# A change to a kernel

A Trainium2 kernel in raw Bass. Each change is traced through the code before it is run; then its result is given, and at the end why.

## The inputs

From the reference program:

~~~python
D_MODEL = 1024
BATCH = 1
SEQ = 1024
DEPTH = 1
PLE_DIM = 256
EPS = 1e-6
HG_HEADS = 4
HG_DK = 128
HG_DV = 128
HG_WIDTH = HG_HEADS * HG_DK
HG_CHUNK = 64
RET_HEADS = 4
RET_DK = 128
RET_DV = 256
RET_QK_WIDTH = RET_HEADS * RET_DK
RET_V_WIDTH = RET_HEADS * RET_DV
RET_CHUNK = 128
ROPE_BASE = 10000.0
IN_SPLITS = [HG_WIDTH, HG_WIDTH, HG_WIDTH, HG_WIDTH,
             RET_QK_WIDTH, RET_QK_WIDTH, RET_V_WIDTH, RET_V_WIDTH,
             D_MODEL, D_MODEL]
IN_TOTAL = sum(IN_SPLITS)
N_GROUPS = 4
EXPERTS_PER_GROUP = 8
N_EXPERTS = N_GROUPS * EXPERTS_PER_GROUP
TOP_K_IN_GROUP = 2
D_EXPERT = 256
kernel_name = 'hybrid_hgrn2_retention_hmoe_block'
_drawn_inputs = setup_inputs
def setup_inputs(seed: int = 0) -> dict:
    key = jax.random.key(seed)
    ks = jax.random.split(key, 24)
    f32 = jnp.float32
    def nrm(k, shape, fan):
        return jax.random.normal(k, shape, f32) * (fan ** -0.5)
    def gain(k, shape):
        return 1.0 + 0.02 * jax.random.normal(k, shape, f32)
    return {
        'x': jax.random.normal(ks[0], (BATCH, SEQ, D_MODEL), f32),
        'p': jax.random.normal(ks[1], (DEPTH, BATCH, SEQ, PLE_DIM), f32),
        'mix_norm': gain(ks[2], (DEPTH, D_MODEL)),
        'w_in': nrm(ks[3], (DEPTH, D_MODEL, IN_TOTAL), D_MODEL),
        'hg_lb_logits': 0.5 * jax.random.normal(ks[4], (DEPTH + 1, HG_WIDTH), f32),
        'hg_norm': gain(ks[5], (DEPTH, HG_DV)),
        'ret_norm': gain(ks[6], (DEPTH, RET_DV)),
        'w_branch_a': nrm(ks[7], (DEPTH, HG_WIDTH, D_MODEL), HG_WIDTH),
        'w_branch_b': nrm(ks[8], (DEPTH, RET_V_WIDTH, D_MODEL), RET_V_WIDTH),
        'w_out': nrm(ks[9], (DEPTH, D_MODEL, D_MODEL), D_MODEL),
        'ffn_norm': gain(ks[10], (DEPTH, D_MODEL)),
        'w_router_group': nrm(ks[11], (DEPTH, D_MODEL, N_GROUPS), D_MODEL),
        'b_router_group': 0.01 * jax.random.normal(ks[12], (DEPTH, N_GROUPS), f32),
        'w_router_expert': nrm(ks[13], (DEPTH, D_MODEL, N_EXPERTS), D_MODEL),
        'b_router_expert': 0.01 * jax.random.normal(ks[14], (DEPTH, N_EXPERTS), f32),
        'w_expert_gate': nrm(ks[15], (DEPTH, N_EXPERTS, D_MODEL, D_EXPERT), D_MODEL),
        'w_expert_up': nrm(ks[16], (DEPTH, N_EXPERTS, D_MODEL, D_EXPERT), D_MODEL),
        'w_expert_down': nrm(ks[17], (DEPTH, N_EXPERTS, D_EXPERT, D_MODEL), D_EXPERT),
        'ple_norm': gain(ks[18], (DEPTH, D_MODEL)),
        'w_ple_gate': nrm(ks[19], (DEPTH, D_MODEL, D_MODEL), D_MODEL),
        'w_ple_proj': nrm(ks[20], (DEPTH, PLE_DIM, D_MODEL), PLE_DIM),
        'final_norm': gain(ks[21], (D_MODEL,)),
    }
def setup_inputs(seed=0):
    import zlib
    import numpy as np
    out = dict(_drawn_inputs(seed))
    spreads = {}
    factors = {'hg_norm': 10.97,
     'ret_norm': 11.892,
     'b_router_group': 6.343,
     'b_router_expert': 14.468,
     'ple_norm': 64.0,
     'final_norm': 7.563,
     'ffn_norm': 3.167}
    for name, (base, spread) in spreads.items():
        noise = np.random.default_rng([zlib.crc32(name.encode()), seed]).standard_normal(out[name].shape)
        drawn = base * np.exp(spread * noise) if base else spread * noise
        out[name] = __import__('jax').numpy.asarray(drawn.astype(out[name].dtype))
    for name, factor in factors.items():
        out[name] = (out[name] * factor).astype(out[name].dtype)
    return out
~~~

## The kernel

This version passes the check below. Parts that the changes do not touch are left out, as marked.

~~~python
from contextlib import ExitStack
import numpy as np
import concourse.bass as bass
import concourse.mybir as mybir
F32 = mybir.dt.float32
F32R = mybir.dt.float32r
I32 = mybir.dt.int32
ALU = mybir.AluOpType
ACT = mybir.ActivationFunctionType
AX = mybir.AxisListType
P = 128
S = 1024
D = 1024
KT = D // P
TT = S // P
HALF = 512
EPS = 1e-6
HG_HEADS, HG_DK, HG_DV = 4, 128, 128
HG_CHUNK = 64
HG_NC = S // HG_CHUNK
RET_HEADS, RET_DK, RET_DV = 4, 128, 256
HG_W = HG_HEADS * HG_DV
RET_QK = RET_HEADS * RET_DK
RET_V = RET_HEADS * RET_DV
VW = HG_W + RET_V
HEADS = HG_HEADS + RET_HEADS
# ... lines 27 to 37 left out
DE = 256
PAIRS = 2 * S
# ... lines 40 to 54 left out
    def __init__(self, eng, sem, base=0):
        self.eng, self.sem, self.base, self.n = eng, sem, base, 0
# ... lines 57 to 60 left out
    def wait(self, n=None):
# ... lines 62 to 72 left out
def at(i, n):
    return isinstance(i, int) and i == n
# ... lines 75 to 81 left out
class Memory:
# ... lines 83 to 98 left out
    def sem(self, name):
        self.sems.append(self.nc.alloc_semaphore(f"{self.stage}_{name}"))
        return self.sems[-1]
    def block(self):
        return self.ctx.enter_context(self.nc.Block())
def three_passes(nc, out, parts):
    n = len(parts)
    for k, (sh, sl, mh, ml) in enumerate(parts):
# ... lines 107 to 126 left out
    def load(self, sp, i, u, src, kt=KT):
# ... lines 128 to 141 left out
def normalised_values(nc, dram, kept):
    W, BLOCKS, QUARTERS = 512, (HI, RV, RV + 512), 4
    KQ = KT // QUARTERS
    with Memory(nc, "vals") as m:
# ... lines 146 to 154 left out
        sums = m.ps("sums", [P, 4, W])
# ... lines 156 to 159 left out
        step_hi_ok, step_lo_ok = m.sem("step_hi_ok"), m.sem("step_lo_ok")
        summed, mean_ok, rooted, rstd_ok = m.sem("summed"), m.sem("mean_ok"), m.sem("rooted"), m.sem("rstd_ok")
# ... lines 162 to 174 stand in the diff
        @block.sync
        def _(sp):
# ... lines 177 to 195 left out
            for u, src in enumerate(first_weights(dram, "hgrn")):
                sp.dma_start(ring_raw[:, u], src).then_inc(kept["asked"]["hgrn"][u], 16)
            sp.wait_ge(full, TT)
            for n in range(QUARTERS):
                load_w(2, n)
        @block.scalar
        def _(act):
            def weights(b, n):
                act.wait_ge(w_in[n], 16 * (b + 1))
                if b == 2:
                    act.wait_ge(full, TT)
# ... lines 207 to 226 left out
            def store(b, t):
                act.wait_ge(full, group(b, t) + 1)
# ... lines 229 to 261 left out
        @block.vector
        def _(dve):
# ... lines 264 to 268 left out
            def scale(t):
# ... lines 270 to 273 left out
                nc.vector.reciprocal(stat[:, 3, t:t + 1], stat[:, 2, t:t + 1]).then_inc(rstd_ok, 1)
                dve.wait_ge(rstd_ok, t + 1)
# ... lines 276 to 295 left out
            def store(b, t):
                dve.wait_ge(full, group(b, t) + 1)
# ... lines 298 to 326 left out
        @block.tensor
        def _(pe):
# ... lines 329 to 336 left out
            def products(b, t, halfway=None):
# ... lines 338 to 355 left out
                mm.then_inc(full, 1)
# ... lines 357 to 365 left out
def first_weights(dram, stage):
    w_in = dram["w_in"].rearrange("(k p) c -> p k c", p=P)
    cols = {"hgrn": (HF, HQ), "reten": (RQ + P, RK + P), "gate": (HGATE + 2 * P, HGATE + 3 * P)}[stage]
    return [w_in[:, :, c:c + P] for c in cols]
def project_block(nc, pe, ring, kept, i, u, sums, per_done, halves=(0, 1)):
    pe.wait_ge(ring.lo_ok, 2 * i + u + 1)
    for half in halves:
        cols = slice(half * HALF, (half + 1) * HALF)
        mm = three_passes(nc, sums[:, half, :],
                          [(ring.hi[:, u, k, :], ring.lo[:, u, k, :], kept["hT_hi"][:, k, cols],
                            kept["hT_lo"][:, k, cols]) for k in range(KT)])
    if 1 in halves:
        mm.then_inc(per_done, 1)
def hgrn_heads(nc, dram, kept):
# ... lines 380 to 382 left out
    with Memory(nc, "hgrn") as m:
        raw, swapped, copied, swap_ok = kept["raw"], kept["swapped"], kept["copied"], kept["swap_ok"]
        sig_z, sig_minus_z, sig_q = raw[:, 0], raw[:, 1], m.sb("sig_q", [P, S])
        f, q = m.sb("f", [P, S]), m.sb("q", [P, S])
        Q, K, totals = m.sb("q_scaled", [P, 2, S]), m.sb("k_scaled", [P, 2, S]), m.sb("totals", [P, 2, S])
# ... lines 388 to 391 left out
        logits = m.sb("logits", [P, 2, HG_HEADS])
        lb = m.sb("lb", [P, 4, HG_HEADS])
        tick = m.sb("tick", [P, NL + 1])
        ticked = m.sem("ticked")
        sums = kept["sums"]
        pairs = m.ps("pairs", [P, 2, TT, HG_CHUNK])
        turned = [m.ps("turned0", [P, 4, P]), m.ps("turned1", [P, 4, P])]
        consts, bound_d, bound, zeroed = m.sem("consts"), m.sem("bound_d"), m.sem("bound"), m.sem("zeroed")
        projected, sig, f_ok, k_ok = m.sem("projected"), m.sem("sig"), m.sem("f_ok"), m.sem("k_ok")
# ... lines 401 to 404 left out
        out_ok, out_stored = m.sem("out_ok"), m.sem("out_stored")
        ring = Ring(nc, m, KT, P, projected, slots=kept["weight_slots"], asked=kept["asked"]["hgrn"],
                    split=kept["hgrn_split"])
# ... lines 408 to 416 stand in the diff
            if i == HG_HEADS - 1:
                return kv[0][half]
            return sums[:, 1, half].rearrange("p (t v) -> p t v", v=P)
        def total(i, h):
            start = S - 2 * S // h
            return f[:] if h == 1 else totals[:, i % 2, start:start + S // h]
# ... lines 423 to 425 left out
        def halves(t, h):
            v = t.rearrange("p (n two h) -> p n two h", two=2, h=h)
# ... lines 428 to 433 stand in the diff
                ring.load(sp, i, 0, w_in[:, :, HF + i * HG_DK:HF + (i + 1) * HG_DK])
                ring.load(sp, i, 1, w_in[:, :, HQ + i * HG_DK:HQ + (i + 1) * HG_DK])
            ring.load(sp, HG_HEADS, 0, w_in[:, :, RK:RK + RET_DK])
            ring.load(sp, HG_HEADS, 1, w_in[:, :, RQ:RQ + RET_DK])
            ring.ask(sp, 2 * HG_HEADS + 2, first_weights(dram, "reten"), kept["asked"]["reten"])
            exchange_halves(sp, raw, swapped, copied, swap_ok, 0)
        @block.scalar
        def _(act):
# ... lines 442 to 445 left out
            def gates_z(i):
                act.wait_ge(projected, 2 * i + 1)
# ... lines 448 to 456 left out
            def gates_q(i):
                act.wait_ge(projected, 2 * i + 2)
# ... lines 459 to 461 left out
            def retention_hi(u):
                act.wait_ge(kept["asked"]["reten"][u], 16)
                act.wait_ge(projected, 2 * HG_HEADS + u + 1)
                nc.scalar.copy(ring.hi[:, u], ring.raw[:, u]).then_inc(kept["reten_split"][0], 1)
            def retention_copy(u):
                act.wait_ge(projected, 2 * HG_HEADS + u + 1)
# ... lines 468 to 472 left out
            for i in range(HG_HEADS):
                if i + 1 < HG_HEADS:
                    gates_z(i + 1)
                if i + 2 <= HG_HEADS:
                    ring.split_hi(act, i + 2, 0)
                if i + 1 == HG_HEADS:
# ... lines 479 to 483 left out
                if i + 1 < HG_HEADS:
                    gates_q(i + 1)
                if i + 2 <= HG_HEADS:
                    ring.split_hi(act, i + 2, 1)
                if i + 1 == HG_HEADS:
                    retention_copy(1)
                    retention_hi(1)
                for half in range(2):
                    act.wait_ge(out_ok, 2 * i + half + 1)
                    nc.scalar.copy(values[:, 4 * half:4 * half + 4, i * HG_DV:(i + 1) * HG_DV],
# ... lines 494 to 499 stand in the diff
            dve.wait_ge(consts, 32)
            nc.vector.tensor_tensor(lb[:, 0, :], logits[:, 0, :], logits[:, 1, :], ALU.subtract).then_inc(bound_d, 1)
            dve.wait_ge(zeroed, 3)
# ... lines 503 to 530 left out
            def mask(i, n):
# ... lines 532 to 535 left out
                if i and n == 0:
                    dve.wait_ge(out_ok, 2 * i)
                nc.vector.tensor_copy(tick[:, level:level + 1], lb[:, 3, 0:1]).then_inc(ticked, 1)
                nc.vector.copy_predicated(scores[:], bc(masks[:, level, :], 1, TT), pairs[:, n % 2]).then_inc(masked, 1)
            def states(i, g):
# ... lines 541 to 543 left out
                if i and g == 0:
                    dve.wait_ge(out_ok, 2 * i)
# ... lines 546 to 560 left out
            for i in range(HG_HEADS):
# ... lines 562 to 570 left out
                if i + 1 < HG_HEADS:
                    block_totals(i + 1)
                if i + 2 <= HG_HEADS:
# ... lines 574 to 576 left out
                if i + 1 < HG_HEADS:
# ... lines 578 to 580 left out
        @block.tensor
        def _(pe):
            def piece(i, u, n, steps=(0, 1, 2, 3)):
                half, part = PIECES[n]
                if n == 0 and steps[0] == 0:
# ... lines 586 to 590 left out
                    if i >= 2 and u == 0:
                        pe.wait_ge(out_stored, 2 * (i - 1))
# ... lines 593 to 600 left out
                if n == len(PIECES) - 1 and steps[-1] == 3:
                    mm.then_inc(projected, 1)
# ... lines 603 to 640 left out
            def output(i, half):
                if half == 0:
                    if i + 1 < HG_HEADS:
# ... lines 644 to 657 left out
                mm.then_inc(out_ok, 1)
# ... lines 659 to 661 left out
            pe.wait_ge(zeroed, 3)
            for i in range(HG_HEADS):
# ... lines 664 to 692 left out
def retention_heads(nc, dram, kept):
    NC = TT
    with Memory(nc, "reten") as m:
        SUMS = TT // RET_HEADS
# ... lines 697 to 699 left out
        rot = m.sb("rot", [P, 2, S])
        q_in = m.sb("q_in", [P, S])
# ... lines 702 to 704 left out
        cos, sin = m.sb("cos", [P, S]), m.sb("sin", [P, S])
        intra = m.sb("intra", [P, RET_HEADS, P])
        inter = m.sb("inter", [P, RET_HEADS, P])
        to_state = m.sb("to_state", [P, RET_HEADS])
        decay = m.sb("decay", [P, RET_HEADS])
        sums = kept["sums"]
# ... lines 711 to 714 left out
        consts, zeroed = m.sem("consts"), m.sem("zeroed")
        T_bufs = [Board(nc, kept["start"]).pair(f"T_buf{n}", 197 + 2 * n, [P, HALF]) for n in range(4)]
        T_sum, T_hi_ok, T_lo_ok, T_out = m.sem("T_sum"), m.sem("T_hi_ok"), m.sem("T_lo_ok"), [m.sem(f"T_out{n}") for n in range(4)]
        projected = m.sem("projected")
# ... lines 719 to 722 left out
        out_ok, out_stored = m.sem("out_ok"), m.sem("out_stored")
        squared, reduced = m.sem("squared"), m.sem("reduced")
        means, rooted, rstd_ok = m.sem("means"), m.sem("rooted"), kept["rstd_ok"]
        ring = Ring(nc, m, KT, P, projected, slots=kept["weight_slots"], asked=kept["asked"]["reten"],
                    split=kept["reten_split"])
# ... lines 728 to 734 stand in the diff
            parts = [(values[:, t, 0:HG_W], mean[:, t, 0:HG_HEADS], HG_DV) for t in range(SUMS * i, SUMS * i + SUMS)]
            if i:
                col = HG_W + (i - 1) * RET_DV
                parts += [(values[:, 2 * g:2 * g + 2, col:col + RET_DV], mean[:, 2 * g:2 * g + 2, HG_HEADS + i - 1], RET_DV)
                          for g in range(4)]
            return parts
        def T_high(act, i, n):
            at, buf, out = {1: (3, 2, 48 * i), 2: (5, 2, 48 * i + 16), 4: (7, 2, 48 * i + 32), 3: (10, 1, 32 * i + 16)}[n]
            act.wait_ge(T_sum, 10 * i + at)
            if out:
                act.wait_ge(T_out[buf], out)
            if n != 3 and (n != 1 or i):
                act.wait_ge(T_lo_ok, 4 * i + T_ORDER.index(n))
            nc.scalar.copy(T_bufs[buf][1][:], T_bufs[T_AT[n]][0][:]).then_inc(T_hi_ok, 1)
        def T_store(sp, i, n):
            nth, hi_at, lo_at = T_ORDER.index(n), (1 if n == 3 else 2), T_AT[n]
            for part, buf, ready in ((0, hi_at, T_hi_ok), (1, lo_at, T_lo_ok)):
                sp.wait_ge(ready, 4 * i + nth + 1)
                sp.dma_start(dram["quarter_sums"][n - 1, part, :, i, :], T_bufs[buf][1][:].bitcast(F32)).then_inc(T_out[buf], 16)
        T_ORDER = (1, 2, 4, 3)
        T_AT = {1: 0, 2: 1, 4: 3, 3: 0}
        def parts_before(i):
# ... lines 757 to 762 stand in the diff
            T_store(sp, 0, 1)
            T_store(sp, 0, 2)
            def head(i):
# ... lines 766 to 768 left out
                if i + 2 == RET_HEADS:
                    ring.load(sp, i + 1, 0, w_in[:, :, HGATE:HGATE + P])
                    ring.load(sp, i + 1, 1, w_in[:, :, HGATE + P:HGATE + 2 * P])
                if i + 2 < RET_HEADS:
                    ring.load(sp, i + 1, 0, w_in[:, :, RQ + (i + 2) * RET_DK:RQ + (i + 3) * RET_DK])
                    ring.load(sp, i + 1, 1, w_in[:, :, RK + (i + 2) * RET_DK:RK + (i + 3) * RET_DK])
                if i + 1 == RET_HEADS:
                    ring.ask(sp, 2 * RET_HEADS, first_weights(dram, "gate"), kept["asked"]["gate"])
                for n in T_ORDER if i else T_ORDER[2:]:
                    T_store(sp, i, n)
            for i in range(RET_HEADS):
                head(i)
            for buf, stores in enumerate((2, 2, 3, 1)):
                sp.wait_ge(T_out[buf], 16 * stores * RET_HEADS)
        @block.scalar
        def _(act):
            def copies(i, u):
                act.wait_ge(rot_ok, 2 * i)
                act.wait_ge(swap_ok, 32 * i)
                act.wait_ge(projected, 2 * i + u - 1)
                nc.scalar.copy(raw[:, u, :], sums[:, u].rearrange("p a b -> p (a b)")).then_inc(copied, 1)
            def head(i):
# ... lines 791 to 798 left out
                for n, (src, _, _) in enumerate(parts_of(i), parts_before(i)):
                    if n >= 2:
                        act.wait_ge(reduced, n - 1)
                    if n == parts_before(i) + SUMS:
                        act.wait_ge(out_stored, 4 * i)
# ... lines 804 to 810 left out
                for u in range(2):
                    if i + 1 < RET_HEADS:
                        copies(i + 1, u)
                        if i + 2 <= RET_HEADS:
                            ring.split_hi(act, i + 1, u)
                    else:
                        act.wait_ge(kept["asked"]["gate"][u], 16)
                        act.wait_ge(projected, 2 * RET_HEADS - 1 + u)
# ... lines 819 to 821 left out
                            T_high(act, i, n)
                if i + 1 == RET_HEADS:
# ... lines 824 to 829 stand in the diff
            for i in range(RET_HEADS):
                head(i)
# ... lines 832 to 837 stand in the diff
                dve.wait_ge(copied, 2 * i + 2)
                nc.vector.tensor_tensor(rot[:], raw[:], bc(cos[:], 1, 2), ALU.mult).then_inc(parts, 1)
# ... lines 840 to 845 left out
            def head(i):
# ... lines 847 to 865 left out
                def T_low(n):
                    dve.wait_ge(T_hi_ok, 4 * i + T_ORDER.index(n) + 1)
                    buf = T_AT[n]
                    nc.vector.tensor_tensor(T_bufs[buf][1][:], T_bufs[buf][0][:],
                                            T_bufs[1 if n == 3 else 2][1][:].bitcast(F32), ALU.subtract).then_inc(T_lo_ok, 1)
                def T_begin():
                    if i:
                        dve.wait_ge(T_out[0], 32 * i)
                    T_make(3, 0, (B12[0], B11[0], ALU.subtract), (B12[1], ALU.add), (B11[1], ALU.subtract))
                    if i:
                        dve.wait_ge(T_out[1], 32 * i)
                    T_make(5, 1, (B22[0], T_bufs[0][0][:], ALU.subtract), (B22[1], ALU.add))
                def T_middle():
                    T_low(1)
                    if i:
                        dve.wait_ge(T_out[3], 16 * i)
                    T_make(7, 3, (B21[0], T_bufs[1][0][:], ALU.subtract), (B21[1], ALU.add))
                def T_third():
                    if i:
                        T_low(2)
                    dve.wait_ge(T_out[0], 32 * i + 16)
# ... lines 887 to 892 left out
                def reduce():
                    for n, (_, sums_at, width) in enumerate(parts_of(i), parts_before(i)):
# ... lines 895 to 904 left out
                if i:
                    dve.wait_ge(out_ok, 4 * i)
# ... lines 907 to 915 left out
                if i + 1 == RET_HEADS:
                    dve.wait_ge(reduced, parts_before(RET_HEADS))
                    for cols, width in ((slice(0, HG_HEADS), HG_DV), (slice(HG_HEADS, HEADS - 1), RET_DV)):
# ... lines 919 to 922 left out
                if i + 1 < RET_HEADS:
# ... lines 924 to 931 left out
                if i + 1 < RET_HEADS:
                    by_cos(i + 1)
                states(2)
                if i + 1 < RET_HEADS:
                    ring.split_lo(dve, i + 1, 1)
                states(3)
                if i + 1 < RET_HEADS:
                    by_sin(i + 1)
                else:
# ... lines 941 to 945 left out
                    nc.vector.reciprocal(rstd[:, :, 0:HEADS - 1], root[:]).then_inc(rstd_ok, 1)
            for i in range(RET_HEADS):
                head(i)
        @block.tensor
        def _(pe):
            def project(i, u, halves=(0, 1)):
                if 0 in halves:
                    pe.wait_ge(copied, 2 if i == 1 else 2 * i - 1 + u)
                project_block(nc, pe, ring, kept, i - 1, u, sums[:, u], projected, halves)
            def chunk(t, c):
                return t[:, c * P:(c + 1) * P]
            def v_of(i, c):
# ... lines 958 to 963 stand in the diff
                    elif i:
                        pe.wait_ge(out_stored, 4 * i)
# ... lines 966 to 986 left out
                def output(g):
                    if g >= 2 or (i and g == 0):
                        pe.wait_ge(out_stored, 4 * i + g - 1)
# ... lines 990 to 996 left out
                    mm.then_inc(out_ok, 1)
# ... lines 998 to 1003 stand in the diff
                pair(0)
# ... lines 1005 to 1015 left out
                output(1)
# ... lines 1017 to 1023 stand in the diff
    NJ = VW // P
    HG_BLOCKS = HG_W // P
    PLAIN, PARTS, SLOTS_W = 4, 7, 4
    GATED = (NJ - PLAIN) // 2
    COUPLES = GATED + KT
    with Memory(nc, "gate") as m:
        values, y_hi, y_lo, ident = kept["values"], kept["y_hi"], kept["y_lo"], kept["ident"]
        hT_hi, hT_lo = kept["hT_hi"], kept["hT_lo"]
        rstd, rstd_ok = kept["rstd"], kept["rstd_ok"]
        board = Board(nc, kept["start"])
        T_AT = {2: 136, 1: 152, 3: 168, 4: 184}
# ... lines 1035 to 1041 stand in the diff
        hold = kept["hold"]
        staged = kept["staged"]
        product_1, product_5, with_sixth, with_seventh = (hold[:, n] for n in range(4))
        sums = kept["sums"]
        turned = m.ps("turned", [P, 2, TT, P])
        consts = m.sem("consts")
# ... lines 1048 to 1054 stand in the diff
        used, held, combined, table_there = m.sem("used"), m.sem("held"), m.sem("combined"), m.sem("table_there")
        ring = Ring(nc, m, KT, P, projected, slots=kept["weight_slots"], asked=kept["asked"]["gate"],
                    split=kept["gate_split"])
# ... lines 1058 to 1064 stand in the diff
            return HGATE + t * P if t < HG_BLOCKS else RGATE + (t - HG_BLOCKS) * P
        def couple_cols(p):
            if p < GATED:
                return gate_col(PLAIN + 2 * p), gate_col(PLAIN + 2 * p + 1)
# ... lines 1069 to 1081 left out
            return [part[:] for part in T_parts[n]]
        def bank(i):
# ... lines 1084 to 1096 stand in the diff
                sp.wait_ge(silu_ok, PLAIN + 2 * p + 2)
                sp.dma_start(dram["sigs"][p - GATED], staged).then_inc(sig_out, 16)
            def load(p):
                for u, col in enumerate(couple_cols(p)):
                    if p:
                        sp.wait_ge(w_lo_ok, PARTS * (p - 1) + 6 + u)
                    else:
# ... lines 1104 to 1109 stand in the diff
                for part in range(2):
                    sp.dma_start(T_parts[n][part][:].bitcast(F32), dram["quarter_sums"][n - 1, part]).then_inc(T_in[n], 16)
# ... lines 1112 to 1120 left out
        @block.scalar
        def _(act):
# ... lines 1123 to 1125 left out
                nc.scalar.activation(sq[:, g % 2, :].rearrange("p (t c) -> p t c", t=2),
                                     values[:, 2 * g:2 * g + 2, VW - RET_DV:VW], ACT.Square).then_inc(squared, 1)
# ... lines 1128 to 1135 stand in the diff
                if i in (0, 4, 6):
                    act.wait_ge(loaded[i // 6], 16 * p + 16)
# ... lines 1138 to 1141 left out
                else:
                    act.wait_ge(projected, PLAIN - 3 + g // 2)
# ... lines 1144 to 1146 left out
                nc.scalar.copy({0: product_1, 2: product_5}[i], bank(i)).then_inc(held, 1)
            def gates(p, u):
# ... lines 1149 to 1155 stand in the diff
                else:
                    act.wait_ge(y_ok, NJ - 1 + u)
                nc.scalar.activation(staged[:, 2 * u:2 * u + 2], sums[:, u], ACT.Silu if p < GATED else ACT.Sigmoid
                                     ).then_inc(silu_ok, 1)
            def y_high(k):
                act.wait_ge(used, PARTS * (COUPLES - 1) + 2 + k // 4)
# ... lines 1162 to 1168 stand in the diff
                    square(2 * t + 1)
                gate(t + 1)
# ... lines 1171 to 1177 left out
            for p in range(COUPLES):
                last = p + 1 == COUPLES
                if p == GATED:
                    act.wait_ge(rstd_ok, 2)
# ... lines 1182 to 1206 left out
        @block.vector
        def _(dve):
            V = nc.vector
            def scale(t):
# ... lines 1211 to 1216 stand in the diff
                dve.wait_ge(squared, g + 1)
                V.reduce_sum(mean[:, 2 * g:2 * g + 2], sq[:, g % 2, :].rearrange("p (t c) -> p t c", t=2),
                             AX.X).then_inc(reduced, 1)
            def y(t):
                dve.wait_ge(silu_ok, t + 1)
                dve.wait_ge(turned_ok, t + 1)
                gain = hg_gain[:, 0:1] if t < HG_BLOCKS else ret_gain[:, t % 2:t % 2 + 1]
                V.scalar_tensor_tensor(out=block_of(values, t).rearrange("p (h a) b -> p h a b", h=2),
                                       in0=turned[:, t % 2].rearrange("p (h a) b -> p h a b", h=2), scalar=gain,
                                       in1=silu_of(t), op0=ALU.mult, op1=ALU.mult).then_inc(y_ok, 1)
# ... lines 1227 to 1257 left out
                V.tensor_tensor(bank(i), bank(i), with_sixth, ALU.add).then_inc(combined, 1)
            def y_low(k):
# ... lines 1260 to 1265 stand in the diff
                scale(t + 1)
                if t < 2:
# ... lines 1268 to 1272 left out
            scale(PLAIN - 1)
# ... lines 1274 to 1279 left out
            V.reciprocal(rstd[:, :, HEADS - 1], root[:]).then_inc(rstd_ok, 1)
            y(PLAIN - 2)
            low(0, 2)
            low(0, 3)
            for p in range(COUPLES):
                last = p + 1 == COUPLES
                gated = 0 < p <= GATED
                if gated:
                    y(PLAIN - 2 + 2 * p)
                low(p, 4)
                weight_sum(p, 4)
                if p < GATED:
                    scale(PLAIN + 2 * p)
                add_first(p)
                low(p, 5)
                if p <= GATED:
                    y(PLAIN - 1 + 2 * p)
# ... lines 1297 to 1301 left out
                if p < GATED:
                    scale(PLAIN + 1 + 2 * p)
# ... lines 1304 to 1324 left out
        @block.tensor
        def _(pe):
            def turn(t):
                pe.wait_ge(scaled_ok, t + 1)
                if t >= 2:
                    pe.wait_ge(y_ok, t - 1)
# ... lines 1331 to 1333 left out
            def product(p, i):
                g = PARTS * p + i
                pe.wait_ge(w_lo_ok, g + 1)
                if i < 2:
                    pe.wait_ge(silu_ok, PLAIN - 1 + 2 * p + i)
# ... lines 1339 to 1346 left out
                for k in range(KT // 2):
                    nc.tensor.matmul(bank(i), wh[:, k], mh[:, k], start=(i < 4 and k == 0), stop=False, skip_group_check=True)
                    nc.tensor.matmul(bank(i), wh[:, k], ml[:, k], start=False, stop=False, skip_group_check=True)
                    mm = nc.tensor.matmul(bank(i), wl[:, k], mh[:, k], start=False, stop=(k == KT // 2 - 1),
# ... lines 1351 to 1359 stand in the diff
                        turn(PLAIN - 2 + 2 * p + i // 3)
                    product(p, i)
class Board:
    def __init__(self, nc, start):
        self.nc, self.start = nc, start
    def at(self, name, kib, shape, dt=F32):
        return self.nc.alloc_sbuf_tensor_at(f"two_{name}", shape, dt, offset=self.start + int(kib * 1024))
    def pair(self, name, kib, shape):
        return self.at(name + "_raw", kib, shape), self.at(name + "_lo", kib, shape, F32R)
class ExpertRing:
    def __init__(self, nc, m, board):
        self.nc = nc
        self.slots = [board.pair(f"chunk{n}", kib, [P, CHUNK]) for n, kib in enumerate(RAW_AT)]
        self.his = [board.at(f"hi{n}", kib, [P, CHUNK], F32R) for n, kib in enumerate(HI_AT)]
# ... lines 1374 to 1411 left out
def second_part(nc, dram, kept, out):
# ... lines 1413 to 1418 left out
    with Memory(nc, "two") as m:
        board = Board(nc, kept["start"])
# ... lines 1421 to 1428 left out
        sig = board.at("sig", 184, [P, 2, S])
# ... lines 1430 to 1435 left out
        m_hi, (m_raw, m_lo) = board.at("m_hi", 0, [P, KT, S], F32R), board.pair("m", 32, [P, KT, S])
        wo_cols = [(0, 256), (256, 256), (512, 512)]
        wo_raw, wo_lo = zip(*(board.pair(f"wo{n}", kib, [P, KT, c]) for n, (kib, (_, c)) in
                              enumerate(zip((192, 88, 104), wo_cols))))
        wo_hi = [board.at(f"wo{n}_hi", kib, [P, KT, c], F32R) for n, (kib, (_, c)) in enumerate(zip((64, 96, 120), wo_cols))]
# ... lines 1441 to 1458 left out
        e8, e8b, s8 = (board.at(n, 149.1875 + 0.125 * i, [P, 4, N]) for i, n in enumerate(("e8", "e8b", "s8")))
# ... lines 1460 to 1474 left out
        gmax, m1, m2, gsum, gw, p2, den, inv = (board.at(n, 204.34375 + i / 32, [P, T]) for i, n in enumerate(
# ... lines 1476 to 1486 left out
        summed, mean_ok, rooted, rstd_ok = m.sem("summed"), m.sem("mean_ok"), m.sem("rooted"), m.sem("rstd_ok")
# ... lines 1488 to 1496 left out
        silu = board.at("silu", 40, [P, 2, DE])
        hT_hi, hT_lo = board.at("hT2_hi", 42, [P, 2, KD, P], F32R), board.at("hT2_lo", 44, [P, 2, KD, P], F32R)
        zeroed = m.sem("zeroed")
# ... lines 1500 to 1503 left out
        silu_ok, h_ok, h_turned = m.sem("silu_ok"), m.sem("h_ok"), m.sem("h_turned")
        hT_hi_ok, hT_lo_ok, y_ok = m.sem("hT_hi_ok"), m.sem("hT_lo_ok"), m.sem("y_ok")
        owner_ok, over_placed, over_slots_mm = m.sem("owner_ok"), m.sem("over_placed"), m.sem("over_slots_mm")
        over_slots_ok = m.sem("over_slots_ok")
        o = {n: m.sem("over_" + n) for n in ("w_in", "gathered", "x_turned", "w_hi", "w_lo", "xT_hi", "xT_lo", "gu", "silu",
# ... lines 1509 to 1526 left out
        gate = board.at("gate", 0, [P, D])
# ... lines 1528 to 1540 left out
        block = m.block()
# ... lines 1542 to 1562 left out
        def further(eng, n, before, body, after=None):
# ... lines 1564 to 1572 left out
        def _(dve):
# ... lines 1574 to 1606 left out
            V.tensor_tensor(kept["sums"][:, 1, 0], kept["sums"][:, 1, 0], kept["hold"][:, 2], ALU.add).then_inc(last_sum, 1)
# ... lines 1608 to 1638 left out
            def statistics(t, between=None):
# ... lines 1640 to 1645 left out
                V.reciprocal(stat[:, 4, t:t + 1], stat[:, 3, t:t + 1]).then_inc(rstd_ok, 1)
            def logit(t):
                dve.wait_ge(routed, t + 1)
                dve.wait_ge(rstd_ok, t + 1)
# ... lines 1650 to 1759 left out
            V.tensor_scalar(tok[:], dst[:], FAR | (S - 1), None, ALU.bitwise_and).then_inc(slots_ok, 1)
# ... lines 1761 to 1802 left out
            for e in range(EXPERTS):
# ... lines 1804 to 1810 left out
                dve.wait_ge(silu_ok, e + 1)
                V.tensor_tensor(silu[:, e % 2, :], silu[:, e % 2, :], banks[:, 2 + e % 2, DE:2 * DE], ALU.mult).then_inc(h_ok, 1)
# ... lines 1813 to 1871 left out
            def spill(j):
# ... lines 1873 to 1879 left out
                dve.wait_ge(o["silu"], j + 1)
                V.tensor_tensor(silu[:, 0, :], silu[:, 0, :], banks[:, 2, DE:2 * DE], ALU.mult).then_inc(o["h"], 1)
# ... lines 1882 to 1920 left out
            def mix(t):
# ... lines 1922 to 1926 left out
                for half in range(2):
# ... lines 1928 to 1930 left out
                    V.tensor_tensor(gate[:, cols], products, gate[:, cols], ALU.mult).then_inc(mixed, 1)
                    dve.wait_ge(mixed, 4 * t + 2 * half + 1)
                    V.tensor_tensor(x2[:, t, cols], x2[:, t, cols], gate[:, cols], ALU.add).then_inc(mixed, 1)
            def last_mix():
# ... lines 1935 to 1937 left out
                for n, (cols, _, bank, c) in enumerate(LAST_PARTS):
                    width = cols.stop - cols.start
                    dve.wait_ge(gate_ok, 2 * t + n + 1)
                    V.tensor_tensor(gate[:, cols], banks[:, bank, c:c + width], gate[:, cols], ALU.mult).then_inc(mixed, 1)
                    dve.wait_ge(mixed, 4 * t + 2 * n + 1)
                    V.tensor_tensor(x2[:, t, cols], x2[:, t, cols], gate[:, cols], ALU.add).then_inc(mixed, 1)
# ... lines 1944 to 1989 left out
        def _(sp):
# ... lines 1991 to 2002 left out
            sp.dma_start(dram["sigs"][KT - 1], kept["staged"]).then_inc(sig_out, 16)
# ... lines 2004 to 2062 left out
            for t in range(TT + 2):
                if t < TT:
# ... lines 2065 to 2067 left out
                    for k in range(2):
                        sp.dma_start(r[:, u, k, :], dram["results"][k * S + t * P:k * S + (t + 1) * P, :]).then_inc(
# ... lines 2070 to 2081 left out
        def _(act):
# ... lines 2083 to 2094 left out
            A.activation(kept["staged"][:, 2:4], kept["sums"][:, 1], ACT.Sigmoid).then_inc(last_sig, 1)
# ... lines 2096 to 2129 left out
            for t in range(TT):
# ... lines 2131 to 2136 left out
                act.wait_ge(rstd_ok, t + 1)
# ... lines 2138 to 2151 left out
            def store(e):
# ... lines 2153 to 2155 left out
                for half in range(2):
                    A.copy(y[:, e % YS, half * HALF:(half + 1) * HALF], banks[:, 5 + half, :]).then_inc(y_ok, 1)
# ... lines 2158 to 2167 left out
            for e in range(EXPERTS):
# ... lines 2169 to 2179 left out
                A.activation(silu[:, e % 2, :], banks[:, 2 + e % 2, 0:DE], ACT.Silu).then_inc(silu_ok, 1)
# ... lines 2181 to 2207 left out
            def spill(j):
# ... lines 2209 to 2214 left out
                A.activation(silu[:, 0, :], banks[:, 2, 0:DE], ACT.Silu).then_inc(o["silu"], 1)
# ... lines 2216 to 2243 left out
            def gates(t):
                act.wait_ge(rstd3, t + 1)
                for half in range(2):
# ... lines 2247 to 2250 left out
                    A.activation(gate[:, cols], banks[:, 2 + half, :], ACT.Sigmoid, scale=stat[:, 3, t:t + 1]).then_inc(gate_ok, 1)
# ... lines 2252 to 2314 left out
        def _(pool):
            def gather(b, column, sem):
                pool.indirect_dma_start(x[:, b, :], None, dram["rows"], bass.IndirectOffsetOnAxis(ap=column, axis=0),
                                        bounds_check=S - 1, oob_is_err=False).then_inc(sem, 16)
# ... lines 2319 to 2321 left out
            nc.gpsimd.memset(tok[:], FAR).then_inc(zeroed, 1)
            pool.wait_ge(out_full, 16)
            nc.gpsimd.memset(x[:], 0.0).then_inc(zeroed, 1)
            pool.wait_ge(zeroed, 2)
# ... lines 2326 to 2333 left out
            for s in range(EXPERTS + 2):
# ... lines 2335 to 2339 left out
                if 0 <= e:
                    pool.wait_ge(y_ok, 2 * e + 2)
# ... lines 2342 to 2356 left out
        def _(pe):
# ... lines 2358 to 2519 left out
            def last_down(e):
# ... lines 2521 to 2526 left out
                if e:
                    pe.wait_ge(y_ok, 2 * e)
# ... lines 2529 to 2552 left out
            def over_slots():
# ... lines 2554 to 2559 left out
                pe.wait_ge(y_ok, 2 * EXPERTS - 2)
# ... lines 2561 to 2574 left out
            def proj(t):
                if t == 0:
                    pe.wait_ge(f_lo_ok, 4)
                elif t == 1:
                    pe.wait_ge(last_y, 2)
                    pe.wait_ge(y_ok, 2 * EXPERTS - 2)
# ... lines 2581 to 2641 left out
def shape_constants():
# ... lines 2643 to 2649 left out
    angle = np.arange(S, dtype=f32)[None, :] * inv[:, None]
    c["cos"] = np.tile(np.cos(angle), (2, 1)).astype(f32)
    c["sin"] = np.concatenate([-np.sin(angle), np.sin(angle)], axis=0).astype(f32)
    lg = np.log1p(-np.exp2(-5.0 - np.arange(RET_HEADS)))
# ... lines 2654 to 2666 left out
    c["pair_ids"] = (tok + S * np.arange(2)[None, :, None] + 1).astype(f32)
    c["ret_decay"] = np.tile(np.exp(P * lg)[None, :], (P, 1)).astype(f32)
    return c
def build(nc, dram, out):
    dram = dict(dram)
    Memory.sems.clear()
    dram["rows"] = nc.dram_tensor("rows", [S, D], F32, kind="Internal").ap()
# ... lines 2674 to 2676 left out
    with Memory(nc, "kept") as top:
        kept = {"ident": top.sb("ident", [P, P])}
        with Memory(nc, "mix") as mix:
            kept["start"] = nc.sbuf_base
            kept["hT_hi"] = mix.sb("hT_hi", [P, KT, S], F32R)
            kept["hT_lo"] = mix.sb("hT_lo", [P, KT, S], F32R)
            kept["weight_slots"] = Ring.slots(mix, KT, P, "w")
            kept["asked"] = {stage: [mix.sem(f"{stage}_asked{u}") for u in range(2)]
                             for stage in ("hgrn", "reten", "gate")}
            kept["rstd"] = nc.alloc_sbuf_tensor_at("kept_rstd", [P, TT, HEADS], F32, offset=kept["start"] + RSTD_AT * 1024)
            kept["merge_asked"] = [nc.alloc_semaphore(f"merge_asked{u}") for u in range(2)]
            kept["merge_split"] = [nc.alloc_semaphore(f"merge_split_{part}") for part in ("hi", "lo")]
            kept["hold"], kept["staged"] = (Board(nc, kept["start"]).at(name, kib, [P, KT, S])[:, 0:KT // 2, HALF:S]
# ... lines 2690 to 2700 stand in the diff
                    normalised_values(nc, dram, kept)
                    kept["raw"], kept["swapped"] = heads.sb("raw", [P, 2, S]), heads.sb("swapped", [P, 2, S])
                    hgrn_heads(nc, dram, kept)
                    retention_heads(nc, dram, kept)
                kept["y_lo"] = mix.sb("y_lo", [P, TT, VW], F32R)
                kept["y_hi"] = mix.sb("y_hi", [P, VW // P, S], F32R)
# ... lines 2707 to 2709 left out
def layout(x, p, mix_norm, w_in, hg_lb_logits, hg_norm, ret_norm, w_branch_a, w_branch_b, w_out,
# ... lines 2711 to 2714 left out
    def chunks(gate, up, down, finals):
        both = np.stack([gate, up], axis=2).reshape(EXPERTS, 2, KT // 2, P, 2 * DE).transpose(0, 1, 3, 2, 4)
# ... lines 2717 to 2720 left out
    a = {
        "x": x.reshape(S, D), "w_in": w_in[0],
        "w_a": w_branch_a[0], "w_b": w_branch_b[0], "w_out": w_out[0],
        "w_rg": w_router_group[0], "w_re": w_router_expert[0], "b_rg": b_router_group, "b_re": b_router_expert,
        "w_e": chunks(w_expert_gate[0], w_expert_up[0], w_expert_down[0],
                      [w_ple_proj[0], p.reshape(S, PLE).T] + [w_ple_gate[0][2 * P * n:2 * P * (n + 1)] for n in range(KT // 2)]),
# ... lines 2727 to 2729 left out
        "hg_lb_logits": hg_lb_logits.reshape(2, HG_HEADS, P).transpose(2, 0, 1),
# ... lines 2731 to 2733 left out
def kernel(**inputs):
# ... lines 2735 to 2740 left out
    out = nc.dram_tensor("out", (S, D), F32, kind="ExternalOutput").ap()
    build(nc, dram, out)
    result = run_bass_kernel_spmd(nc, [arrays], core_ids=[0])
    return result.results[0]["out"].reshape(1, S, D)
~~~

## The check

Each version is built for the chip and then run in the instruction-level simulator with its race detector on. The run must end, and the outputs must be finite and agree with the reference within bounds. A version can fail by a data race, a semaphore race, a deadlock, NaN or inf, wrong values, a read of memory that it has not written, or a refusal by the build. The simulator fills memory that was never written with NaN and refuses most reads of bytes that still belong to an earlier tile.

## Change 1, to the kernel above

~~~diff
--- before.py
+++ after.py
@@ -162,13 +162,14 @@
         scaled, turned_ok, hT_hi_ok, hT_lo_ok = m.sem("scaled"), m.sem("turned_ok"), m.sem("hT_hi_ok"), m.sem("hT_lo_ok")
         w_hi_ok, w_lo_ok, full = m.sem("w_hi_ok"), m.sem("w_lo_ok"), m.sem("full")
         stored = [m.sem("stored_act"), m.sem("stored_dve")]
-        block = m.block()
+        block = kept["block"]
         def x(t):
             return values[:, t, HG_W:VW]
         def quarter(n):
             return slice(n * KQ, (n + 1) * KQ)
         def group(b, t):
             return b * TT + t
+        kept["vals_full"] = full
         def store_before(eng, g):
             if g >= 4:
                 eng.wait_ge(stored[g % 2], (g - 4) // 2 + 1)
@@ -408,9 +409,10 @@
         values, ident = kept["values"], kept["ident"]
         w_in = dram["w_in"].rearrange("(k p) c -> p k c", p=P)
         SU = 15
+        kept["hgrn_out_ok"], kept["hgrn_stored"] = out_ok, out_stored
         kv = [[pairs[:, n].rearrange("p t c -> p (t c)").rearrange("p (t v) -> p t v", v=P) for n in range(2)],
               [turned[0], turned[1]]]
-        block = m.block()
+        block = kept["block"]
         def z_of(i):
             return sums[:, 1].rearrange("p a b -> p (a b)")
         def outs(i, half):
@@ -428,6 +430,7 @@
             return v[:, :, 0, :], v[:, :, 1, :]
         @block.sync
         def _(sp):
+            sp.wait_ge(kept["vals_full"], 3 * TT)
             sp.dma_start(masks[:], dram["hg_masks"]).then_inc(consts, 16)
             sp.dma_start(logits[:], dram["hg_lb_logits"]).then_inc(consts, 16)
             for i in range(HG_HEADS):
@@ -494,6 +497,7 @@
                                    outs(i, half)).then_inc(out_stored, 1)
         @block.vector
         def _(dve):
+            dve.wait_ge(kept["vals_full"], 3 * TT)
             nc.vector.memset(scores[:], 0.0).then_inc(zeroed, 1)
             nc.vector.memset(state[:, 0, :], 0.0).then_inc(zeroed, 1)
             nc.vector.memset(lb[:, 3, :], 0.0).then_inc(zeroed, 1)
@@ -728,7 +732,8 @@
         values, ident = kept["values"], kept["ident"]
         w_in = dram["w_in"].rearrange("(k p) c -> p k c", p=P)
         SU = NC - 1
-        block = m.block()
+        kept["reten_out_ok"], kept["reten_stored"] = out_ok, out_stored
+        block = kept["block"]
         def outs_of(g):
             return keys_ps[:].rearrange("p a b -> p (a b)").rearrange("p (u v) -> p u v", u=2) if g % 2 else outs[:]
         def parts_of(i):
@@ -757,6 +762,7 @@
             return sum(len(parts_of(n)) for n in range(i))
         @block.sync
         def _(sp):
+            sp.wait_ge(kept["hgrn_out_ok"], 2 * HG_HEADS)
             for tile, name in ((cos, "cos"), (sin, "sin"), (intra, "ret_intra"), (inter, "ret_inter"),
                                (to_state, "ret_to_state"), (decay, "ret_decay")):
                 sp.dma_start(tile[:], dram[name]).then_inc(consts, 16)
@@ -824,6 +830,12 @@
                     act.wait_ge(means, 2)
                     nc.scalar.activation(root[:], mean[:], ACT.Sqrt).then_inc(rooted, 1)
                 for g in range(4):
+                    if i + 1 == RET_HEADS and g == 2:
+                        for buf, stores in enumerate((2, 2, 3, 1)):
+                            act.wait_ge(T_out[buf], 16 * stores * RET_HEADS)
+                        act.wait_ge(projected, 2 * RET_HEADS - 1)
+                        nc.scalar.activation(kept["first_silu"][:], sums[:, 0].rearrange("p a b -> p (a b)"),
+                                             ACT.Silu).then_inc(kept["silu_ok"], 1)
                     act.wait_ge(out_ok, 4 * i + g + 1)
                     nc.scalar.copy(values[:, 2 * g:2 * g + 2, HG_W + i * RET_DV:HG_W + (i + 1) * RET_DV],
                                    outs_of(g)).then_inc(out_stored, 1)
@@ -832,6 +844,7 @@
         @block.vector
         def _(dve):
             to = Steps(dve, T_sum)
+            dve.wait_ge(kept["hgrn_out_ok"], 2 * HG_HEADS)
             nc.vector.memset(state[:, 0, :], 0.0).then_inc(zeroed, 1)
             dve.wait_ge(zeroed, 1)
             def by_cos(i):
@@ -958,6 +971,8 @@
                 return values[:, c, HG_W + i * RET_DV:HG_W + (i + 1) * RET_DV]
             def head(i):
                 def keys(half):
+                    if i == 0 and half == 0:
+                        pe.wait_ge(kept["hgrn_stored"], 2 * HG_HEADS)
                     pe.wait_ge(rot_ok, 2 * i + 2)
                     if half:
                         pe.wait_ge(k_tok_ok, 2 * i + half)
@@ -998,6 +1013,7 @@
                 if i == 0:
                     project(1, 0)
                     project(1, 1, (0,))
+                    pe.wait_ge(zeroed, 1)
                 else:
                     project(i + 1, 0, (0,))
                 keys(0)
@@ -1017,7 +1033,6 @@
                 updates(3)
                 output(2)
                 output(3)
-            pe.wait_ge(zeroed, 1)
             for i in range(RET_HEADS):
                 head(i)
 def gate_heads(nc, dram, kept):
@@ -1035,7 +1050,7 @@
         T_parts = {n: [board.at(f"T{n}_{part}", kib + 8 * j, [P, KT // 2, HALF], F32R) for j, part in enumerate(("hi", "lo"))]
                    for n, kib in T_AT.items()}
         sq = board.at("sq_g", T_AT[4], [P, 2, HALF])
-        silu = board.at("silu_g", 200, [P, S])
+        silu = kept["first_silu"]
         S1 = board.at("S1", 204, [P, KT // 2, P])
         mean, root = board.at("mean_g", 206.25, [P, TT]), board.at("root_g", 206.28125, [P, TT])
         hg_gain, ret_gain = board.at("hg_gain", 206.3125, [P, 1]), board.at("ret_gain", 206.34375, [P, 2])
@@ -1048,7 +1063,7 @@
         squared, reduced = m.sem("squared"), m.sem("reduced")
         means, rooted = m.sem("means"), m.sem("rooted")
         projected, scaled_ok, turned_ok = m.sem("projected"), m.sem("scaled_ok"), m.sem("turned_ok")
-        silu_ok, y_ok = m.sem("silu_ok"), m.sem("y_ok")
+        silu_ok, y_ok = kept["silu_ok"], m.sem("y_ok")
         T_in = {n: m.sem(f"T{n}_in") for n in T_AT}
         loaded = [m.sem(f"couple_in{u}") for u in range(2)]
         w_sums, w_hi_ok, w_lo_ok = m.sem("w_sums"), m.sem("w_hi_ok"), m.sem("w_lo_ok")
@@ -1058,7 +1073,7 @@
         merge_asked, (merge_hi, merge_lo), sig_out = kept["merge_asked"], kept["merge_split"], kept["sig_out"]
         y_hi_ok, y_lo_ok = kept["y_hi_ok"], kept["y_lo_ok"]
         w_in = dram["w_in"].rearrange("(k p) c -> p k c", p=P)
-        block = m.block()
+        block = kept["block"]
         def of_ring(t):
             return (t - 2) // 2, t % 2
         def gate_col(t):
@@ -1084,13 +1099,14 @@
             return {0: sums[:, 0, 0], 4: sums[:, 0, 0], 1: sums[:, 1, 1], 2: sums[:, 0, 1], 5: sums[:, 0, 1],
                     3: sums[:, 1, 0], 6: sums[:, 1, 0]}[i]
         def silu_of(t):
-            if t < PLAIN:
+            if t < PLAIN - 1:
                 return silu[:].rearrange("p (h a b) -> p h a b", h=2, b=P)
             return staged[:, 2 * (t % 2):2 * (t % 2) + 2].rearrange("p h (a b) -> p h a b", b=P)
         def block_of(tile, t):
             return tile[:, :, t * P:(t + 1) * P]
         @block.sync
         def _(sp):
+            sp.wait_ge(kept["hgrn_out_ok"], 2 * HG_HEADS)
             sp.dma_start(hg_gain[:], dram["hg_norm"]).then_inc(consts, 16)
             sp.dma_start(ret_gain[:], dram["ret_norm"]).then_inc(consts, 16)
             def store(p):
@@ -1104,6 +1120,8 @@
                         sp.wait_ge(ring.lo_ok, PLAIN - 3 + u)
                     sp.dma_start(ring.raw[:, u], w_in[:, :, col:col + P]).then_inc(loaded[u], 16)
             load(0)
+            sp.wait_ge(kept["reten_out_ok"], 4 * RET_HEADS)
+            sp.wait_ge(rstd_ok, 1)
             for n in T_AT:
                 if n == 4:
                     sp.wait_ge(reduced, 4)
@@ -1128,8 +1146,10 @@
             def gate(t):
                 if t >= 2:
                     act.wait_ge(projected, t - 1)
-                if t:
-                    act.wait_ge(y_ok, t)
+                if t == PLAIN - 1:
+                    nc.scalar.activation(staged[:, 2:4], sums[:, t % 2], ACT.Silu).then_inc(silu_ok, 1)
+                    return
+                act.wait_ge(y_ok, t)
                 nc.scalar.activation(silu[:], sums[:, t % 2].rearrange("p a b -> p (a b)"), ACT.Silu).then_inc(silu_ok, 1)
             def high(p, i):
                 g = PARTS * p + i
@@ -1149,7 +1169,7 @@
                 act.wait_ge(combined, 5 * p + 4 + u)
                 if p < GATED:
                     t = PLAIN + 2 * p + u
-                    if t >= PLAIN + 2:
+                    if t >= PLAIN + 1:
                         act.wait_ge(y_ok, t - 1)
                 elif p > GATED:
                     act.wait_ge(sig_out, 16 * (p - GATED))
@@ -1162,7 +1182,7 @@
                 if k == 0:
                     act.wait_ge(y_ok, NJ)
                 nc.scalar.copy(y_hi[:, k, :].rearrange("p (a b) -> p a b", b=P), block_of(values, k)).then_inc(y_hi_ok, 1)
-            gate(0)
+            act.wait_ge(kept["reten_out_ok"], 4 * RET_HEADS)
             for t in range(PLAIN - 1):
                 if t < 2:
                     square(2 * t)
@@ -1211,6 +1231,7 @@
                 head = t if t < HG_BLOCKS else HG_HEADS + (t - HG_BLOCKS) // 2
                 if head == HEADS - 1:
                     dve.wait_ge(rstd_ok, 2)
+                    dve.wait_ge(kept["reten_stored"], 4 * RET_HEADS)
                 V.tensor_tensor(block_of(values, t), block_of(values, t),
                                 rstd[:, :, head:head + 1].to_broadcast([P, TT, P]), ALU.mult).then_inc(scaled_ok, 1)
             def reduce(g):
@@ -1260,6 +1281,7 @@
                 dve.wait_ge(y_hi_ok, k + 1)
                 V.tensor_tensor(block_of(y_lo, k), block_of(values, k),
                                 y_hi[:, k, :].bitcast(F32).rearrange("p (a b) -> p a b", b=P), ALU.subtract).then_inc(y_lo_ok, 1)
+            dve.wait_ge(rstd_ok, 1)
             scale(0)
             dve.wait_ge(consts, 32)
             for t in range(PLAIN - 2):
@@ -1351,9 +1373,12 @@
                                           skip_group_check=True)
                 mm.then_inc(used, 1)
             for t in range(PLAIN - 2):
+                pe.wait_ge(silu_ok, t + 1)
+                project_block(nc, pe, ring, kept, *of_ring(t + 2), sums[:, t % 2], projected, (0,))
+                if t == 0:
+                    pe.wait_ge(kept["reten_stored"], 4 * RET_HEADS)
                 turn(t)
-                pe.wait_ge(silu_ok, t + 1)
-                project_block(nc, pe, ring, kept, *of_ring(t + 2), sums[:, t % 2], projected)
+                project_block(nc, pe, ring, kept, *of_ring(t + 2), sums[:, t % 2], projected, (1,))
             for p in range(COUPLES):
                 for i in range(PARTS):
                     if p <= GATED and i in (0, 3):
@@ -2690,11 +2715,13 @@
                                             for name, kib in (("hold", 0), ("staged", 32)))
             kept["sig_out"] = nc.alloc_semaphore("sig_out")
             kept["y_hi_ok"], kept["y_lo_ok"] = nc.alloc_semaphore("y_hi_ok"), nc.alloc_semaphore("y_lo_ok")
-            kept["rstd_ok"] = mix.sem("rstd_ok")
+            kept["rstd_ok"], kept["silu_ok"] = mix.sem("rstd_ok"), mix.sem("silu_ok")
+            kept["first_silu"] = Board(nc, kept["start"]).at("silu_g", 200, [P, S])
             kept["copied"], kept["swap_ok"] = mix.sem("copied"), mix.sem("swap_ok")
             for stage in ("hgrn", "reten", "gate"):
                 kept[f"{stage}_split"] = [mix.sem(f"{stage}_split_{part}") for part in ("hi", "lo")]
             with Memory(nc, "front") as front:
+                kept["block"] = front.block()
                 kept["sums"] = front.ps("sums", [P, 2, 2, HALF])
                 with Memory(nc, "heads") as heads:
                     kept["values"] = heads.sb("values", [P, TT, VW])
~~~

### Trace

1. Hunks in order.
 - vals: shared `kept["block"]`; exports `full` as `vals_full`.
 - hgrn: exports `out_ok` and `out_stored`; shared block; SP and DVE wait `vals_full` 24.
 - reten: same exports; SP and DVE wait `hgrn_out_ok` 8. In the last head at g==2, ACT waits all `T_out` and `projected` 7, then writes `first_silu` from `sums[:, 0]` and increments `silu_ok`. PE `keys` waits `hgrn_stored` 8. `zeroed` wait moves into head 0, after the projections.
 - gate: `silu` and `silu_ok` come from kept; SP waits `reten_out_ok` 16 and `rstd_ok` 1 before the T loads; `gate(3)` writes `staged[:, 2:4]`; `gates` waits `y_ok` from t=5; `gate(0)` becomes a wait; `scale` gains waits; PE splits the projection around `turn`.
 - build: new names, with the block entered in `front`.

2. Names. `silu_ok`, `first_silu` and `block` are set before `normalised_values`. `vals_full`, the hgrn names and the reten names are each set by the stage preceding their reader. `kept["sums"]` belongs to `front`, and gate uses it, so gate runs inside that block. All names resolve.

3. vals to hgrn, SBUF. Heap bytes of vals are reused by `masks`, `scores`, `state`, `raw`. Is a vals operand still read? `full` gets one increment per group, 3*8 = 24, so at 24 every vals matmul is complete. The splits and transposes feeding those matmuls are then complete too. ACT's first write to `raw` follows `act.wait_ge(projected, 2 * i + 1)`, a PE event after all vals matmuls. Ordered.

4. vals to hgrn, PSUM and `values`. vals `sums` [P,4,512] takes 4 banks, as do hgrn `pairs` (2) and `turned` (2). The last vals stores by ACT and DVE still read those banks after `full` is 24. `pe.wait_ge(zeroed, 3)` follows DVE memsets queued behind its stores. Work in `pairs` and `turned` needs gate results that ACT issues after its stores. Both drains precede the overwrite, and the same chains cover PE reads of `values`.

5. hgrn to reten. `outs(3, half)` is `kv[0][half]`, in `pairs`, which reten's banks reuse. PE's early `project(1, 0)` writes only `sums`, guarded by `pe.wait_ge(copied, 2 if i == 1 ...)`; earlier outputs in `sums[:, 1]` were drained before `piece(4, 0)` by `out_stored` 6. The reused banks start at `keys(0)`, behind `hgrn_stored` 8. `zeroed` 1 still precedes `keys(0)`. No cycle arises: ACT's hgrn copies need only PE's hgrn outputs.

6. reten SBUF over hgrn SBUF: the `cos` loads and the DVE memset wait for the eighth hgrn output. ACT itself waited `out_ok` 8. All hgrn SBUF consumers feed that output, except DVE's copies into `tick`, which the `masked` increments behind them on DVE cover.

7. Does ACT read its own hgrn stores too early? Head 0 of reten squares `values[:, t, 0:HG_W]` for t = 0, 1, which ACT copied in hgrn. The printed loop has no wait for n = 0, 1. Same-engine order alone is not a visibility fence: the Trainium skill reports stale reads of a just-written result by the next instruction. The old barrier covered this. Lines 791-798, before the loop, and 804-810, which begin in it, are left out; an ACT wait on anything after `keys(0)` would carry `hgrn_stored` 8. The printed lines do not decide this, so it remains a risk rather than a finding.

8. First silu. Address 200..204 KiB overlaps `T_bufs` at 199, 201 and 203. Stores per head are (2, 2, 3, 1), times 4 heads times 16; ACT waits all of them. Stores wait on hi and lo, so buffer users are done. `projected` 7 is `project(4, 0)`, the last producer of `sums[:, 0]`, already awaited by the gate split.

9. Can that wait deadlock? PE `output(2)` waits `out_stored` 13 and `output(3)` waits 14; ACT stored g = 0 and 1 already. `updates(3)` precedes `output(2)`, so DVE states need nothing from g = 2. SP stores wait only T semaphores, and ACT's printed T_high calls precede the g loop. No cycle shows.

10. Gate squares. `square(0)` and `square(1)` read columns ACT wrote at g = 0 and 1. ACT waits `reten_out_ok` 16, and PE reached that after `out_stored` 14, so both stores are complete. `square(2)` and `square(3)` follow `gate(1)`, whose `y_ok` 1 needs `turn(0)`, behind `reten_stored` 16. These same-engine reads close transitively.

11. `sq_g` at 184 KiB: DVE's final reciprocal reading reten `root` is not awaited by ACT. The allocation of `root` is left out, so overlap cannot be shown. T loads, by contrast, wait `rstd_ok` 1 and `reten_out_ok` 16; n = 4 also waits `reduced` 4.

12. Gate counts. Reten gives `silu_ok` 1; `gate(1)`, `gate(2)`, `gate(3)` make 4. PE t = 0: silu 1, half 0, `reten_stored` 16, `turn(0)`, half 1, `projected` 1. `y(0)` gives `y_ok` 1, then `gate(1)` gives silu 2. PE t = 1: project, `turn(1)` (scale(1) precedes y(0)), `projected` 2. `gate(2)` needs `projected` 1 and `y_ok` 2; `gate(3)` needs `projected` 2. Products 0 and 1 wait silu 3 and 4, so `sums` is drained. Progress throughout.

13. `staged` lies over `hT_lo`, k 0..3, columns 512 up. `gate(3)` writes k = 2, 3 after `projected` 2, the last gate ring projection. `silu_of(3)` gives `staged[:, 2:4]`, shape [P,2,512] on both sides. The next writer is t = 5, waiting `y_ok` 4, so `y(3)` has read it. t = 4 writes the other half.

14. DVE `scale`: head 7 waits `reten_stored` 16 and `rstd_ok` 2; `scale(0)` waits `rstd_ok` 1, after the HG squares. `turned` reuses reten PSUM only after `reten_stored` 16. `load(0)` follows SP's final `T_out` waits.

15. Weighing. No printed line shows a fault. The riskiest access on the printed lines is `first_silu` over `T_bufs`, closed by the four `T_out` waits. A data race on ACT's first reten squares is the leading alternative, followed by `sq_g` against `root`. The removed barriers appear replaced, so a pass is expected.

Verdict before the run: it passes the check (chance of passing: 66 in 100).

### Result

The version passed the check. It also gave the right result on a Trainium2 chip.

## Why change 1 passed

A near version failed with a data race:

~~~text
RaceCondition: Single-core race (core 0)
WRITE(two_T1_hi_4249) without proper synchronization with prior op READ(reten_root) which is DVE instruction #430, but this WRITE is only synchronized with DVE instructions through #429. The current op is SDMA packets on HWDGE queue of SP (qSPDynamicHW) engines 0,1,2,3,4,5,6,7,8,9,10,11,12,13,14,15 (#96 on engine 0).
Prior Instruction I-3579 : DVE Reciprocal wait:S[reten_rooted]>=1 out=[dt.float32@kept_rstd_49_set:[[64, 128], [8, 8], [1, 7]]] in=[dt.float32@reten_root_set:[[56, 128], [1, 56]]]  update:S[mix_rstd_ok]++1
[cut]
~~~

From that version to this one:

~~~diff
--- before.py
+++ after.py
@@ -1122,4 +1122,5 @@
             load(0)
             sp.wait_ge(kept["reten_out_ok"], 4 * RET_HEADS)
+            sp.wait_ge(rstd_ok, 1)
             for n in T_AT:
                 if n == 4:
~~~

With the per-stage `m.block()` gone, gate's SP loads can start while reten's DVE tail still runs. The easiest break is the T load over reten's heap. `T_AT` puts `T1_hi` at 152 KiB, and the near version's message shows that SP's DMA into `two_T1_hi_4249` was not ordered after the read of `reten_root` by DVE instruction #430, the Reciprocal.

That version had `sp.wait_ge(kept["reten_out_ok"], 4 * RET_HEADS)`. The message says that the write is synchronized with DVE only through #429, so neither that wait nor any earlier wait of SP covers #430: all sixteen outputs can be done while `nc.vector.reciprocal(rstd[:, :, 0:HEADS - 1], root[:]).then_inc(rstd_ok, 1)` is still pending. The added `sp.wait_ge(rstd_ok, 1)` waits on that instruction's own completion. The gate's reciprocal increments `rstd_ok` later on the same queue, so the value 1 is reten's. Before the change the end of reten's own block protected the pair.

The rule comes from the code and the message: a write over reused SBUF must be ordered after the last reader itself; another engine's later-looking result that does not depend on that read is not enough. The Trainium skill's big-picture page agrees that engines run in parallel and meet only through semaphores.

The trace in hindsight. The forecast was right. Step 11 decided it: it set the reciprocal's read of `root` beside the T loads and noted that these "wait `rstd_ok` 1". Step 15 then named `first_silu` over `T_bufs` as the riskiest access; the near run showed the T load to be the place that broke.

The message puts `reten_root`, 224 bytes per partition, at `T1_hi`, 152 to 160 KiB, so it cannot reach `sq_g` at 184; that doubt is settled. Step 7 rested on left-out lines: the pass shows that the checker reports nothing for those reads, but not which line orders them. Step 4's drain order and step 9's freedom from a cycle also lean partly on lines not printed.

To carry over. When separate stage blocks are merged into one, list for each DMA into reused SBUF the last reader of the old bytes, and check that the DMA is ordered after that reader, as by a wait on its own increment; a count of finished outputs does not cover statistics work that the outputs do not depend on.
